# A change to a kernel

A Trainium2 kernel in Tile. Each change is traced through the code before it is run; then its result is given, and at the end why.

## The inputs

From the reference program:

~~~python
D_MODEL = 2048
BATCH = 1
SEQ = 256
DEPTH = 2
N_A_LAYERS = DEPTH // 2
N_B_LAYERS = DEPTH - N_A_LAYERS
SSD_EXPAND = 2
SSD_D_INNER = SSD_EXPAND * D_MODEL
SSD_HEAD_DIM = 64
SSD_N_HEADS = SSD_D_INNER // SSD_HEAD_DIM
SSD_N_GROUPS = 8
SSD_HEADS_PER_GROUP = SSD_N_HEADS // SSD_N_GROUPS
SSD_D_STATE = 128
SSD_CONV_W = 4
SSD_CHUNK = 256
SSD_BC_DIM = SSD_N_GROUPS * SSD_D_STATE
SSD_CONV_DIM = SSD_D_INNER + 2 * SSD_BC_DIM
SSD_IN_DIM = SSD_D_INNER + SSD_CONV_DIM + SSD_N_HEADS
DIL_PATTERNS = ((128, 1), (512, 4), (2048, 16))
DIL_N_GROUPS = len(DIL_PATTERNS)
DIL_HEADS = 8
DIL_HEAD_DIM = 128
DIL_Q_WIDTH = DIL_N_GROUPS * DIL_HEADS * DIL_HEAD_DIM
DIL_OUT_WIDTH = DIL_HEADS * DIL_HEAD_DIM
DIL_IN_DIM = DIL_Q_WIDTH + DIL_OUT_WIDTH
DIL_KV_DIM = 2 * DIL_Q_WIDTH
DIL_BLOCK = 128
DEEPNORM_ALPHA = (2 * DEPTH) ** 0.25
DEEPNORM_BETA = (8 * DEPTH) ** -0.25
LN_EPS = 1e-5
RMS_EPS = 1e-5
kernel_name = "hybrid_yoco_ssd_dilated_alibi_deepnorm"
def setup_inputs(seed: int = 0) -> dict:
    key = jax.random.key(seed)
    ks = jax.random.split(key, 20)
    f32 = jnp.float32
    nA, nB, D = N_A_LAYERS, N_B_LAYERS, D_MODEL
    nrm = lambda k, shp, sc: jax.random.normal(k, shp, f32) * sc
    dt0 = jnp.exp(jax.random.uniform(ks[8], (nA, SSD_N_HEADS), f32,
                                     np.log(1e-3), np.log(1e-1)))
    return {
        "x": nrm(ks[0], (BATCH, SEQ, D), 1.0),
        "c": nrm(ks[1], (BATCH, D), 1.0),
        "ada_w": nrm(ks[2], (DEPTH, D, 3 * D), 0.1 * D ** -0.5),
        "ada_b": nrm(ks[3], (DEPTH, 3 * D), 0.01),
        "ln_g": 1.0 + nrm(ks[4], (DEPTH, D), 0.01),
        "ln_b": nrm(ks[5], (DEPTH, D), 0.01),
        "a_in_w": nrm(ks[6], (nA, D, SSD_IN_DIM), D ** -0.5),
        "a_conv_w": nrm(ks[7], (nA, SSD_CONV_W, SSD_CONV_DIM), SSD_CONV_W ** -0.5),
        "a_conv_b": nrm(ks[9], (nA, SSD_CONV_DIM), 0.01),
        "a_dt_bias": dt0 + jnp.log(-jnp.expm1(-dt0)),
        "a_A_log": jnp.log(jax.random.uniform(ks[10], (nA, SSD_N_HEADS), f32, 1.0, 16.0)),
        "a_D": 1.0 + nrm(ks[11], (nA, SSD_N_HEADS), 0.01),
        "a_norm_g": 1.0 + nrm(ks[12], (nA, SSD_D_INNER), 0.01),
        "a_out_w": nrm(ks[13], (nA, SSD_D_INNER, D), DEEPNORM_BETA * SSD_D_INNER ** -0.5),
        "kv_w": nrm(ks[14], (D, DIL_KV_DIM), D ** -0.5),
        "b_in_w": nrm(ks[15], (nB, D, DIL_IN_DIM), D ** -0.5),
        "b_out_w": nrm(ks[16], (nB, DIL_OUT_WIDTH, D), DEEPNORM_BETA * DIL_OUT_WIDTH ** -0.5),
    }
def setup_inputs(seed=0):
    import zlib
    import numpy as np
    out = dict(_drawn_inputs(seed))
    spreads = {}
    factors = {'ada_b': 6.572, 'ln_g': 4.032, 'ln_b': 3.886, 'a_conv_b': 8.0, 'a_D': 8.0, 'a_norm_g': 8.0}
    for name, (base, spread) in spreads.items():
        noise = np.random.default_rng([zlib.crc32(name.encode()), seed]).standard_normal(out[name].shape)
        drawn = base * np.exp(spread * noise) if base else spread * noise
        out[name] = __import__('jax').numpy.asarray(drawn.astype(out[name].dtype))
    for name, factor in factors.items():
        out[name] = (out[name] * factor).astype(out[name].dtype)
    return out
~~~

## The kernel

This version passes the check below. Parts that the changes do not touch are left out, as marked.

~~~python
from contextlib import ExitStack
import numpy as np
import concourse.bass as bass
import concourse.tile as tile
from concourse import mybir
from concourse._compat import with_exitstack
F32 = mybir.dt.float32
F32R = mybir.dt.float32r
I32 = mybir.dt.int32
AF = mybir.ActivationFunctionType
ALU = mybir.AluOpType
AX = mybir.AxisListType
PSUM = bass.MemoryType.PSUM
DRAM = bass.MemoryType.DRAM
P = 128
L = 256
D = 2048
KT = D // P
DI = 4096
G = 8
HPG = 8
NH = 64
H = 8
NG = 3
ALPHA = 4.0 ** 0.25
EPS = 1e-5
SCALE = 128.0 ** -0.5
NEG = -1.0e30
SLOPES = [2.0 ** (-8.0 * n / 24.0) for n in range(1, 25)]
_SIZES = [("adab", 2 * 3 * 16), ("convw", 48 * 4), ("convb", 48), ("normg", 32),
# ... lines 31 to 35 left out
NPAR = _o
CI, CT, CM, NCONST = 0, 128, 256, 384
CD, CG, NBIAS = 0, 384, 384 + 384 + 256
@with_exitstack
def trunk(ctx, tc, xT, x, c, par, cst, bias, lnrow, ada, wdt, win, wxs, wout, wk, wv, wbin, wbout, out):
    nc = tc.nc
    V, S, T, PO = nc.vector, nc.scalar, nc.tensor, nc.gpsimd
    cons = ctx.enter_context(tc.tile_pool(name="cons", bufs=1))
    wp = ctx.enter_context(tc.tile_pool(name="wp", bufs=3))
    act = ctx.enter_context(tc.tile_pool(name="act", bufs=1))
    sm = ctx.enter_context(tc.tile_pool(name="sm", bufs=2))
    dr = ctx.enter_context(tc.tile_pool(name="dr", bufs=2, space=DRAM))
    mm = ctx.enter_context(tc.tile_pool(name="mm", bufs=4, space=PSUM))
    aux = None
    def bcast(dst, src, off=0):
        nc.sync.dma_start(dst, bass.AP(tensor=src.tensor, offset=src.offset + off,
                                       ap=[[0, P], [1, dst.shape[-1]]]))
    cb_ = cons.tile([P, D], F32, name="cb_")
    NB = OFF["adab"][1]
    adab_ = cons.tile([P, NB], F32, name="adab")
    prm = cons.tile([P, NPAR - NB], F32, name="prm")
    crow = prm[:48, :P + KT]
    nc.scalar.dma_start(crow, c)
    cc = cons.tile([P, NCONST], F32, name="cc")
    def pv(name):
        a, b = OFF[name]
        return prm[:, a - NB:b - NB]
# ... lines 63 to 65 left out
    cons.tile([P, 32], F32, name="pad")
    SHORT, LONG = (16, 16), (0, 0)
    PLACES = ((0, 0), (32, 32), (48, 48), (8, 8), (16, 48), (48, 16), (0, 32), (32, 0), (0, 16), (16, 0), (24, 24), (16, 32))
    def rows(t, b):
        return t.rearrange("(j r) n -> r j n", r=2)[b]
    def load_piece(src):
        raw = wp.tile([P, 1024], F32, name="raw", bufs=6)
        nc.sync.dma_start(raw, src)
        return raw
    def halves_at(off):
        return [wp.tile([P, 1088], F32R, name=n, bufs=4)[:, o:o + 1024] for n, o in zip(("whi", "wlo"), off)]
    def split(raw, into=None, after=None, off=(0, 0)):
        hi, lo = into or halves_at(off)
        copied.append(S.activation(hi, raw, AF.Copy))
        with tc.issue_after(after) if after is not None else ExitStack():
            latest.append(V.tensor_tensor(lo, raw, hi.bitcast(F32), op=ALU.subtract))
        return hi.rearrange("p (k n) -> p k n", k=2), lo.rearrange("p (k n) -> p k n", k=2)
    jobs, latest, copied, pin = [], [], [], [None]
    upcoming, ready, owed = [], [], []
    def settle():
        while owed:
            with tc.issue_after(copied[-1].ins), tc.issue_after(latest[-1].ins):
                owed.pop(0)()
    def first_or(src, q, off=(0, 0)):
        return ready.pop() if ready else split(load_piece(src[q]), off=off)
    def begin_next():
        if upcoming:
            src, q, off = upcoming.pop(0)
            ready.append(split(load_piece(src[q]), off=off))
    def behind_next():
        stack = ExitStack()
        if ready:
            stack.enter_context(tc.issue_after(copied[-1].ins))
            stack.enter_context(tc.issue_after(latest[-1].ins))
        return stack
    def background(n, every=1):
        state[0] += n
        while state[0] >= every and jobs:
            state[0] -= every
            jobs.pop(0)()
    state = [0]
    def cm_piece(src, q, ps, ahi, alo, k0=0, k1=KT, w=None, after=None, ks=(0, 1)):
        hi, lo = w or split(load_piece(src[q]), after=after, off=SHORT)
        for k in ks:
            kt = 2 * q + k
            for n in range(4):
                o = ps[n // 2][:, n % 2, :]
                c_ = slice(n * P, n * P + P)
                first = kt == k0 and n % 2 == 0
                T.matmul(o, hi[:, k, c_], ahi[:, kt, :], start=first, stop=False, skip_group_check=True)
                T.matmul(o, hi[:, k, c_], alo[:, kt, :], start=False, stop=False, skip_group_check=True)
                T.matmul(o, lo[:, k, c_], ahi[:, kt, :], start=False, stop=kt == k1 - 1, skip_group_check=True)
    def acc_pair(pool=None):
        return [(pool or mm).tile([P, 2, L], F32, name="acc") for _ in range(2)]
    def cm_quad(src, ahi, alo, rate=(0, 1), k0=0, off=SHORT):
        ps = acc_pair()
        for q in range(k0 // 2, KT // 2):
            w = first_or(src, q, off)
            if q == KT // 2 - 1:
                begin_next()
            cm_piece(src, q, ps, ahi, alo, k0=k0, w=w)
            background(*rate)
        return ps
    def cm_wide(src, dst, rate=(0, 1), moving=None, later=False, off=SHORT):
        both, high = moving or (lambda kt: xp[:, kt], lambda kt: xhi[:, kt, :])
        ps = acc_pair()
        for q in range(KT // 4):
            w = first_or(src, q, off)
            if q == 1:
                settle()
            if q == KT // 4 - 1:
                begin_next()
            hi, lo = (t.rearrange("p k n -> p (k n)").rearrange("p (k n) -> p k n", k=4) for t in w)
            for k in range(4):
                kt = 4 * q + k
                for n in range(2):
                    T.matmul(ps[n], hi[:, k, n * P:n * P + P], both(kt), start=kt == 0, stop=False,
                             skip_group_check=True)
                for n in range(2):
                    T.matmul(ps[n][:, 0, :], lo[:, k, n * P:n * P + P], high(kt), start=False, stop=kt == KT - 1,
                             skip_group_check=True)
            background(*rate)
        def put():
            for n in range(2):
                S.activation(dst[:, n, :], ps[n][:, 1, :], AF.Copy)
                V.tensor_tensor(dst[:, n, :], ps[n][:, 0, :], dst[:, n, :], op=ALU.add)
        if later:
            owed.append(put)
        else:
            with behind_next():
                put()
    def tiles(ps):
        return [ps[n // 2][:, n % 2, :] for n in range(4)]
    def tm_piece(src, q, ps, ahi, alo, k0=0, k1=KT, w=None):
        tm_mults(q, w or split(load_piece(src[q])), ps, ahi, alo, k0, k1, range(2))
    def tm_mults(q, w, ps, ahi, alo, k0, k1, blocks, cols=slice(0, 512)):
        hi, lo = (t[:, :, cols] for t in w)
        for k in range(2):
            kt = 2 * q + k
            for b in blocks:
                h_, l_ = ahi(kt)[:, b * P:b * P + P], alo(kt)[:, b * P:b * P + P]
                o, part = ps[b][:, cols], cols != slice(0, 512)
                T.matmul(o, h_, hi[:, k, :], start=kt == k0, stop=False, skip_group_check=part)
                T.matmul(o, h_, lo[:, k, :], start=False, stop=False, skip_group_check=part)
                end = T.matmul(o, l_, hi[:, k, :], start=False, stop=kt == k1 - 1, skip_group_check=part)
        return end
    def tm_pair():
        return [mm.tile([P, 512], F32, name="acc") for _ in range(2)]
    def tm_chunk(src, ahi, alo, nk=KT, rate=(0, 1), k0=0, pre=None, split_end=0):
        ps = tm_pair()
        n = nk // 2 - split_end
        for q in range(k0 // 2, n):
            if pre:
                pre(q)
            w = first_or(src, q)
            if q == 1:
                settle()
            if q == nk // 2 - 1:
                begin_next()
            tm_piece(src, q, ps, ahi, alo, k0, nk, w=w)
            background(*rate)
        held = [(q, split(load_piece(src[q]))) for q in range(n, nk // 2)]
        for b in range(2):
            for q, w in held:
                tm_mults(q, w, ps, ahi, alo, k0, nk, (b,))
        return ps
    def split_act(dst_hi, dst_lo, val, hi_engine=None):
        S.activation(dst_hi, val, AF.Copy)
        return V.tensor_tensor(dst_lo, val, dst_hi.bitcast(F32), op=ALU.subtract)
    magic = cons.tile([P, 2], I32, name="magic")
    V.memset(magic, 0x5F3759DF)
    def rsqrt(v, tag):
        y = sm.tile(list(v.shape), F32, name=tag + "y")
        sh = sm.tile(list(v.shape), I32, name=tag + "s")
        V.tensor_scalar(sh, v.bitcast(I32), 1, None, op0=ALU.logical_shift_right)
        V.tensor_tensor(y.bitcast(I32), magic[:, :v.shape[1]], sh, op=ALU.subtract)
        t = sm.tile(list(v.shape), F32, name=tag + "t")
        for _ in range(3):
            V.tensor_tensor(t, y, y, op=ALU.mult)
            V.scalar_tensor_tensor(t, t, -0.5, v, op0=ALU.mult, op1=ALU.mult)
            V.scalar_tensor_tensor(y, t, 1.5, y, op0=ALU.add, op1=ALU.mult)
        return y
    def rsqrt1(v, tag):
        y = sm.tile([P, 1], F32, name=tag + "y", bufs=1)
        t = sm.tile([P, 1], F32, name=tag + "t", bufs=1)
        V.tensor_scalar(y.bitcast(I32), v.bitcast(I32), -0.5, float(0x5F3759DF - (1 << 22) - (1 << 31)),
                        op0=ALU.mult, op1=ALU.add)
        for _ in range(3):
            V.scalar_tensor_tensor(t, y, v, y, op0=ALU.mult, op1=ALU.mult)
            V.scalar_tensor_tensor(y, t, -1.5, y, op0=ALU.add, op1=ALU.mult)
        return y
    KIND = ("shift", "scale", "gate")
    mod = [cons.tile([P, KT, 3], F32, name=f"mod{i}") for i in range(2)]
    gated = [dr.tile([D], F32, name=f"gated{i}", bufs=1) for i in range(2)]
    adab = adab_.rearrange("p (i k j) -> p i k j", i=2, j=3)
    def shift(i, kt):
        return mod[i][:, kt, 0:1]
    def scale(i, kt):
        return mod[i][:, kt, 1:2]
    def ada_load(pool, layer, kind, ct):
        raw = pool.tile([P, D], F32, name="araw", bufs=2)
        nc.sync.dma_start(raw, ada[layer, KIND.index(kind), ct])
        return raw
    def ada_dot(layer, kind, ct, raw):
        j = KIND.index(kind)
        with tc.issue_after(pin[0]) if pin[0] is not None else ExitStack():
            return V.scalar_tensor_tensor(raw, raw, 1.0, cb_, op0=ALU.mult, op1=ALU.mult,
                                   accum_out=mod[layer][:, ct, j:j + 1])
    def ada_bias(layer, kts, kinds):
        m = mod[layer][:, kts, kinds]
        return V.tensor_tensor(m, m, adab[:, layer, kts, kinds], op=ALU.add)
    def gate_out(layer):
        ada_bias(layer, slice(0, KT), slice(2, 3))
        pt = aux.tile([P, 512], F32, name="aux")[:KT, :P]
        T.transpose(pt, mod[layer][:, :, 2], ident)
        row = sm.tile([KT, P], F32, name="row", bufs=1)
        V.tensor_copy(row, pt)
        nc.sync.dma_start(gated[layer].rearrange("(k p) -> k p", p=P), row)
    def queue(pool, cols):
        loaded = [ada_load(pool, *cols[0])]
        def step(i):
            raw = loaded.pop(0)
            if i + 1 < len(cols):
                loaded.append(ada_load(pool, *cols[i + 1]))
            ada_dot(*cols[i], raw)
        jobs.extend(lambda i=i: step(i) for i in range(len(cols)))
    def drain():
        while jobs:
            jobs.pop(0)()
    hp = act.tile([P, 2, KT, L], F32R, name="actT")
    hhi, hlo = hp[:, 0], hp[:, 1]
    slots = ctx.enter_context(tc.tile_pool(name="slots", bufs=1))
    with ExitStack() as cA:
        pa = cA.enter_context(tc.tile_pool(name="pa", bufs=1))
        pxs = cA.enter_context(tc.tile_pool(name="pxs", bufs=2))
        y = [slots.tile([P, 2, 512], F32, name=f"s{g}") for g in range(G)]
        def as_cm(t):
            return t.rearrange("p b n -> p (b n)").rearrange("p (i l) -> p i l", i=4)
        dtT = pa.tile([P, 2, NH], F32, name="dtT")
        vv = pa.tile([P, 128], F32, name="vv")
        cumT = pa.tile([P, 2, NH], F32, name="cumT")
        dec = pa.tile([P, 2, NH], F32, name="dec")
        cumd = dr.tile([64, L], F32, name="cumd", bufs=1)
        with ExitStack() as cS:
            wp1 = cS.enter_context(tc.tile_pool(name="wp1", bufs=2))
            p0 = cS.enter_context(tc.tile_pool(name="p0", bufs=2))
            szt = [p0.tile([P, 2, 512], F32, name="sz") for _ in range(2)]
# ... lines 273 to 277 left out
            def conv(ps, ct, dst):
                w = pv("convw")[:, 4 * ct:4 * ct + 4]
                acc = p0.tile([P, L], F32, name="cacc", bufs=3)
                S.activation(acc, ps, AF.Identity, bias=pv("convb")[:, ct:ct + 1], scale=w[:, 3:4])
                for j in (2, 1, 0):
                    o = 3 - j
                    V.scalar_tensor_tensor(acc[:, o:], ps[:, :L - o], w[:, j:j + 1], acc[:, o:],
                                           op0=ALU.mult, op1=ALU.add)
                S.activation(dst, acc, AF.Silu)
            def bc_conv(g, t):
                for i in range(2):
                    bc[g + i] = p0.tile([P, 2, L], F32, name="bcm", bufs=3)
                    conv(t[2 * i], 32 + g + i, bc[g + i][:, 0, :])
                    conv(t[2 * i + 1], 40 + g + i, bc[g + i][:, 1, :])
            def xs_conv(g, t):
                xs[g] = pxs.tile([P, 4, L], F32, name="xs")
                for i in range(4):
                    conv(t[i], 4 * g + i, xs[g][:, i, :])
            def hh_(kt):
                return hhi[:, kt, :]
            def hl_(kt):
                return hlo[:, kt, :]
            def xs_wide(g):
                xs[g] = pxs.tile([P, 4, L], F32, name="xs")
                for w in range(2):
                    t = xs[g][:, 2 * w:2 * w + 2, :]
                    cm_wide(wxs[2 * g - 4 + w], t, rate=R, moving=(lambda kt: hp[:, :, kt, :], hh_),
                            off=PLACES[2 * g - 4 + w])
                    for n in range(2):
                        conv(t[:, n, :], 4 * g + 2 * w + n, t[:, n, :])
            def product(kind, g, pre=None):
                if kind == "xs" and g > 1:
                    return xs_wide(g)
                src, k0, part = begun.get((kind, g), (None, 0, None))
                if src is None:
                    src = win[{"bc": g // 2, "xs": 4 + g, "z": 6 + g}[kind]]
                if kind == "z":
                    ps = tm_chunk(src, hh_, hl_, rate=R, k0=k0, pre=pre)
                    if g not in sz:
                        sz[g] = p0.tile([P, 2, 512], F32, name="sz")
# ... lines 318 to 322 left out
                    return
                ps = cm_quad(src, hhi, hlo, rate=R, k0=k0, off=BC[g] if kind == "bc" else SHORT)
                t = tiles(ps)
                if part is not None:
# ... lines 327 to 335 left out
            with ExitStack() as c0:
                pe = c0.enter_context(tc.tile_pool(name="pe", bufs=2))
                full = pe.tile([P, P], F32, name="ones", bufs=1)
                V.memset(full, 1.0)
                def warm(n, at, after=None):
                    for _ in range(n):
                        with tc.issue_after(after.ins) if after is not None else ExitStack():
                            after = T.matmul(at[:, 0, :P], full, full, start=True, stop=True)
                    return after
                at = mm.tile([P, 2, L], F32, name="acc")
                last = warm(6, at)
                crow2 = pe.tile([48, P + KT], F32R, name="crow", bufs=1)
                V.tensor_copy(crow2, crow)
                V.tensor_tensor(crow2[32:, :P], crow[32:, :P], crow2[32:, :P].bitcast(F32), op=ALU.subtract)
                with tc.tile_pool(name="ec", bufs=4, space=PSUM) as ec:
                    for n in range(4):
                        cps = ec.tile([P, 512], F32, name="cps")
                        for j in range(4):
                            with tc.issue_after(last.ins):
                                last = T.matmul(cps[:, j * P:j * P + P],
                                                crow2[:, P + 4 * n + j:P + 4 * n + j + 1].to_broadcast([48, P]),
                                                crow2[:, :P], start=True, stop=True)
                        S.activation(cb_[:, 512 * n:512 * n + 512], cps, AF.Silu)
                    last = warm(14, at, last)
                ex = c0.enter_context(tc.tile_pool(name="ex", bufs=4, space=PSUM))
# ... lines 361 to 363 left out
                def fetch():
                    i = len(raws)
                    if i < len(cols):
                        raws.append(ada_load((wp1, pe)[i // 2 % 2], *cols[i]))
                def fetch_x(kt):
                    xts[kt // 2] = pe.tile([P, 2, L], F32, name="xt")
                    (nc.sync if kt else nc.scalar).dma_start(xts[kt // 2], xT[:, kt:kt + 2, :])
                def h_step():
                    _, kind, kt = cols[h_step.i]
                    raw = raws[h_step.i]
                    h_step.i += 1
                    if kind == "scale" and kt % 2 == 0 and 0 < kt < KT - 2:
                        fetch_x(kt + 2)
                    if not kt and kind == "scale":
                        part0 = mod[0][:, 0, 2:3]
                        V.scalar_tensor_tensor(raw[:, :D // 2], raw[:, :D // 2], 1.0, cb_[:, :D // 2], op0=ALU.mult,
# ... lines 380 to 392 left out
                    if kind == "shift":
# ... lines 394 to 397 left out
                        t = pe.tile([P, L], F32, name="htmp")
                        with tc.issue_after(highs[-1]) if 0 < kt < 4 else ExitStack():
                            S.activation(t, xts[kt // 2][:, kt % 2, :], AF.Identity, bias=shift(0, kt),
                                         scale=scale(0, kt))
                        h_step.t, h_step.high = t, S.activation(hhi[:, kt, :], t, AF.Copy)
                        highs.append(h_step.high.ins)
                        late.append(lambda: V.tensor_tensor(hlo[:, kt, :], t, hhi[:, kt, :].bitcast(F32),
                                                            op=ALU.subtract))
# ... lines 406 to 410 left out
                for row in ("b4:0. b6:0. h z2:0. z1:0. b2:0 x1:0 h", "b2:1. x1:1. z1:1. z4:0 h h",
# ... lines 412 to 414 left out
                    for w in row.split():
                        if w == two:
                            n = -2 if sum(o[0] == -2 for o in order) == sum(o[0] == -1 for o in order) else -1
                            order.append((n, sum(o[0] == n for o in order), False))
                        else:
                            order.append((w[:2], int(w[3]), w[-1] == "."))
                order[-5:-5] = [("dt", 0, False), ("dt", 1, False)]
                source = {"dt": wdt, -2: win[0], -1: win[4], **{n: p[0] for n, p in zip(names, begun.values())}}
                pss = {-2: first[0], -1: first[1]}
                pieces = []
                def fetch_piece():
                    if len(pieces) < len(order):
                        k, q, _ = order[len(pieces)]
                        pieces.append(load_piece(source[k][q]))
                def begin_piece(i):
                    pieces.append(wp.tile([P, 1024], F32, name="raw", bufs=6))
                    nc.sync.dma_start(pieces[i][:, :512], source[order[i][0]][order[i][1]][:, :512])
                def end_piece(i):
                    nc.sync.dma_start(pieces[i][:, 512:], source[order[i][0]][order[i][1]][:, 512:])
                begin, done, ended, halves = {}, set(), [], {}
                def plain(i, after):
                    k = order[i][0]
                    begin[k] = 0
                    if k not in pss:
                        pss[k] = acc_pair()
                    for n in range(4):
                        with tc.issue_after(after.ins):
                            after = T.matmul(pss[k][n // 2][:, n % 2, :], pieces[i][:, n * P:n * P + P], plain.t,
                                             start=n % 2 == 0, stop=False, skip_group_check=True)
                    return after
                def high_half(i):
                    halves[i] = halves_at(SHORT)
                    copied.append(S.activation(halves[i][0][:, 512:], pieces[i][:, 512:], AF.Copy))
                def low_half(i):
                    hi, lo = (t[:, 512:] for t in halves[i])
                    latest.append(V.tensor_tensor(lo, pieces[i][:, 512:], hi.bitcast(F32), op=ALU.subtract))
                    halves[i] = [t.rearrange("p (k n) -> p k n", k=2) for t in halves[i]]
                nc.scalar.dma_start(adab_, par[:, :NB])
# ... lines 453 to 485 left out
                with tc.issue_after(latest[-1].ins):
                    pin[0] = late.pop()().ins
                with tc.issue_after(h_step.high.ins), tc.issue_after(pin[0]):
                    high_half(2)
                    low_half(2)
                fetch_piece()
                fetch()
                def dt_piece(q, raw):
                    if q == 0:
                        pss["dt"] = mm.tile([P, 2, L], F32, name="acc")[:, 0, :]
                    pd = pss["dt"]
                    hi, lo = (t.rearrange("p k n -> p (k n)").rearrange("p (k n) -> p k n", n=P) for t in split(raw, off=SHORT))
                    for k in range(8):
                        kt = 8 * q + k
                        T.matmul(pd, hi[:, k, :], hhi[:, kt, :], start=kt == 0, stop=False)
                        T.matmul(pd, hi[:, k, :], hlo[:, kt, :], start=False, stop=False)
                        T.matmul(pd, lo[:, k, :], hhi[:, kt, :], start=False, stop=kt == KT - 1)
                    if q == 0:
                        return
                    row = pe.tile([64, L], F32, name="dtrow", bufs=1)
                    S.activation(row, pd[:64], AF.Identity, bias=pv("dtb")[:64])
                    pt = mm.tile([P, 2, L], F32, name="acc")[:, 0, :128]
# ... lines 508 to 510 left out
                def put_away(k, ps, add):
                    for w in range(2):
                        place = part[k][1][:, w, :] if k[0] == "z" else part[k][1][:, 2 * w:2 * w + 2, :]
                        with tc.issue_after((latest if add else copied)[-1].ins):
                            if add:
                                V.tensor_tensor(place, ps[w], place, op=ALU.add)
                            else:
                                S.activation(place, ps[w], AF.Copy)
                for i, (k, q, ends) in enumerate(order):
# ... lines 520 to 526 left out
                    for j in (i, i + 1):
                        if j < len(order) and j not in halves and order[j][0] != "dt":
                            with tc.issue_after(highs[j // 2 - 1]) if j in (7, 9) else ExitStack():
                                halves[j] = split(pieces[j], after=dots[0] if j == 5 else None,
                                                  off=LONG if str(order[j][0])[0] == "z" else SHORT)
                    while ended:
                        put_away(*ended.pop())
# ... lines 534 to 536 left out
                    z = str(k)[0] == "z"
                    if k in part and k not in begin:
                        begin[k] = 2 * q
                        pss[k] = tm_pair() if z else acc_pair()
# ... lines 541 to 549 left out
                    while h_step.i < min(len(cols), (4, 4, 5, 6, 6, 7, 8, 8)[i] if i < 8 else 4 + (i + 1) * 4 // 7):
                        h_step()
                    while late and h_step.i % 4 == 0:
                        late.pop()()
                while ended:
# ... lines 555 to 557 left out
            aux = cS.enter_context(tc.tile_pool(name="aux", bufs=2, space=PSUM, reuse_waits="tile"))
            aux2 = cS.enter_context(tc.tile_pool(name="aux2", bufs=2, space=PSUM, reuse_waits="tile"))
            px = pe = cS.enter_context(tc.tile_pool(name="px", bufs=2, reuse_waits="tile"))
            R = (1, 10)
            BC = {2: (32, 32), 4: (48, 48), 6: (32, 48)}
            scratch = wp1.tile([P, D], F32, name="araw")
# ... lines 564 to 579 left out
            pc = aux.tile([P, 512], F32, name="aux")[:, :192].rearrange("p (b h) -> p b h", b=3)
            T.matmul(pc[:, 0:2, :], tri, aT, start=True, stop=True)
            T.matmul(pc[:, 2, :], ones, aT[:, 0, :], start=True, stop=True)
            V.tensor_copy(cumT, pc[:, 0:2, :])
            V.tensor_tensor(dec[:, 0, :], pc[:, 2, :], cumT[:, 0, :], op=ALU.subtract)
# ... lines 585 to 587 left out
            pr = aux.tile([P, 512], F32, name="aux")[:64, :L]
# ... lines 589 to 592 left out
            def stage1(g):
                pcb = aux.tile([P, 512], F32, name="aux")[:, :384].rearrange("p (a n) -> p a n", a=3)
                bm, cm_ = bc[g][:, 0, :], bc[g][:, 1, :]
                T.matmul(pcb[:, 0:3:2, :], bm[:, 0:P], cm_, start=True, stop=True)
                T.matmul(pcb[:, 1, :], bm[:, P:L], cm_[:, P:L], start=True, stop=True)
                cb = px.tile([P, 3, P], F32, name="cb")
                V.tensor_tensor(cb[:, 0:2, :], pcb[:, 0:2, :], tri[:, None, :].to_broadcast([P, 2, P]), op=ALU.mult)
                V.tensor_copy(cb[:, 2, :], pcb[:, 2, :])
                segs = []
                for w in range(2):
                    h0 = g * HPG + 4 * w
                    cbc = px.tile([P, 4, 2, P], F32, name="cbc")
                    nc.sync.dma_start(cbc, bass.AP(tensor=cumd.tensor, offset=cumd.offset + h0 * L,
                                                   ap=[[0, P], [L, 4], [P, 2], [1, P]]))
                    seg = px.tile([P, 4, 2, P], F32, name="seg")
# ... lines 608 to 616 left out
                xd = px.tile([P, 2, 512], F32, name="xd", bufs=1)
                for b in range(2):
                    px_ = aux.tile([P, 512], F32, name="aux")
# ... lines 620 to 628 left out
                    if b == 0:
                        xo = px.tile([P, 512], F32, name="xo", bufs=1)
# ... lines 631 to 635 left out
            def stage2(g, segs, xd, cb, xo):
                ss = sm.tile([P, 2], F32, name="ss")
                po = aux.tile([P, 512], F32, name="aux")
                T.matmul(po, cb[:, 2, :], xo, start=True, stop=True)
                V.tensor_tensor(xo.rearrange("p (h e) -> p h e", h=HPG), po.rearrange("p (h e) -> p h e", h=HPG),
                                dec[:, 1, g * HPG:(g + 1) * HPG, None].to_broadcast([P, HPG, 64]), op=ALU.mult)
                V.tensor_tensor(y[g][:, 1, :], xo, y[g][:, 1, :], op=ALU.add)
                for b in range(2):
                    py = aux2.tile([P, 512], F32, name="py")
                    for hh in range(HPG):
                        e_ = slice(64 * hh, 64 * hh + 64)
                        for t_ in (slice(0, 64), slice(64, 128)):
                            T.matmul(py[t_, e_], segs[hh // 4][:, hh % 4, b, t_], xd[:, b, e_], start=True, stop=True)
                    V.tensor_tensor(y[g][:, b, :], py, y[g][:, b, :], op=ALU.add)
                    V.tensor_tensor(y[g][:, b, :], y[g][:, b, :], sz[g][:, b, :], op=ALU.mult)
                    S.activation(py, y[g][:, b, :], AF.Square, accum_out=ss[:, b:b + 1])
                ms = sm.tile([P, 2], F32, name="ms")
                V.tensor_scalar(ms, ss, 1.0 / 512, EPS, op0=ALU.mult, op1=ALU.add)
                return rsqrt(ms, "a")
            def stage3(g, rs):
                for b in range(2):
                    S.activation(y[g][:, b, :], y[g][:, b, :], AF.Copy, scale=rs[:, b:b + 1])
            def firsts(kind, g):
                if kind == "xs" and g > 1:
                    return [(wxs[2 * g - 4 + w], 0, PLACES[2 * g - 4 + w]) for w in range(2)]
                src, k0, _ = begun.get((kind, g), (None, 0, None))
                if src is None:
                    src = win[{"bc": g // 2, "xs": 4 + g, "z": 6 + g}[kind]]
                return [(src, k0 // 2, LONG if kind == "z" else BC[g] if kind == "bc" else SHORT)]
            for g in range(G - 1):
                for kind in ("bc",) * (g % 2) + ("xs", "z"):
# ... lines 667 to 683 left out
            def last_scores(q):
                if q == 2:
                    stage3(G - 2, rs)
                    st1.extend(stage1(G - 1))
            def y_tiles(g):
                for i in range(4):
                    ct = 4 * g + i
                    if i % 2 == 0:
                        pt = aux.tile([P, 512], F32, name="aux").rearrange("p (i l) -> p i l", i=2)
                    for b in range(2):
                        T.transpose(pt[:, i % 2, b * P:b * P + P], y[g][:, b, i * P:i * P + P], ident)
                    w = pv("normg")[:, ct:ct + 1]
                    hi, lo = (t.rearrange("p (r j) -> p r j", r=2) for t in y_to(ct))
                    by_parity = pt[:, i % 2, :].rearrange("p (j r) -> p r j", r=2)
                    S.activation(hi, by_parity, AF.Copy, scale=w)
                    V.scalar_tensor_tensor(lo, by_parity, w, hi.bitcast(F32), op0=ALU.mult, op1=ALU.subtract)
            y_first = []
            def y_to(ct):
                if ct < 4:
                    return [t[:, ct, :] for t in y_first]
                return yhi[ct // 16][:, ct % 16, :], ylo[ct // 4][:, ct % 4, :]
            def last_product(q):
                last_scores(q)
                if q == 5:
                    y_first.extend(pxs.tile([P, 4, L], F32R, name="xs") for _ in range(2))
                    y_tiles(0)
# ... lines 710 to 712 left out
        aux = ctx.enter_context(tc.tile_pool(name="auxb", bufs=2, space=PSUM, reuse_waits="tile"))
        pn = cA.enter_context(tc.tile_pool(name="pn", bufs=1, reuse_waits="tile"))
        yp = act.tile([P, 2, KT, L], F32R, name="actT")
        yhi = [yp[:, 0], yp[:, 1]]
        ylo = {g: pn.tile([P, 4, L], F32R, name=f"ylo{g}") for g in (1, 2, 3, 4, 7, 5, 6)}
        def y_ahead(q):
            if q % 2 == 0 and q // 2 + 1 < G:
                y_tiles(q // 2 + 1)
        pu = ctx.enter_context(tc.tile_pool(name="pu", bufs=1, side="right"))
        u = [pu.tile([P, D], F32, name=f"u{b}") for b in range(2)]
        st = [sm.tile([P, 5, 6], F32, name=f"st{b}", bufs=1) for b in range(2)]
        def residual(n, ps, b, gate_, xres, c=None):
            c = c or slice(512 * n, 512 * n + 512)
            V.tensor_tensor(gate_[1], ps, gate_[0], op=ALU.mult)
            V.scalar_tensor_tensor(u[b][:, c], xres, ALPHA, gate_[1], op0=ALU.mult, op1=ALU.add)
            V.bn_stats(st[b][:, n, :], u[b][:, c])
        def moments(b, k, diag=None):
            mv = sm.tile([P, 2], F32, name=f"e{b}mv", bufs=1)
            V.bn_aggr(mv, st[b][:, 0:k, :])
            if diag is not None:
                V.tensor_scalar(diag, ident, mv[:, 0:1], -1.0, op0=ALU.mult, op1=ALU.mult)
            ve = sm.tile([P, 1], F32, name=f"e{b}ve", bufs=1)
            V.tensor_scalar(ve, mv[:, 1:2], EPS, 0.5, op0=ALU.add, op1=ALU.mult)
            r = rsqrt1(ve, f"e{b}")
            nb = sm.tile([P, 1], F32, name=f"e{b}nb", bufs=1)
            V.scalar_tensor_tensor(nb, mv[:, 0:1], -1.0, r, op0=ALU.mult, op1=ALU.mult)
            return r, nb
# ... lines 740 to 742 left out
        def normalise(b, c0_, c1_):
            (r, nb), cs_ = norm[b], slice(c0_, c1_)
            if c1_ <= 256 if b == 0 and c0_ < 512 else b == 0 or c1_ <= 512:
                S.activation(u[b][:, cs_], u[b][:, cs_], AF.Identity, bias=nb, scale=r)
            else:
                V.tensor_scalar(u[b][:, cs_], u[b][:, cs_], r, nb, op0=ALU.mult, op1=ALU.add)
        def first_weights(q):
            if q % 3 == 2 and q < 12:
                i = q // 3
                into = [slots.tile([P, 1024], F32R, name=f"s{2 * i + j}") for j in range(2)]
                first_v.append(split(load_piece(wv[2 * (i % 2)][i // 2]), into=into))
# ... lines 754 to 756 left out
        for n in range(4):
            ps = tm_chunk(wout[n], lambda kt: y_to(kt)[0], lambda kt: y_to(kt)[1],
                          nk=2 * KT, rate=(1, 4) if n else (1, 2),
                          pre={0: y_ahead, 3: first_weights}.get(n), split_end=4 if n == 3 else 0)
            if n == 0:
# ... lines 762 to 767 left out
            if n in (0, 3):
                spare = (slots.tile([P, 1024], F32, name="s0") if n == 0 else
                         pn.tile([P, D], F32, name="araw", bufs=2))
            gt = spare[:, 0:512]
            bcast(gt, gated[0], 512 * n)
            for b in range(2):
                xr = pn.tile([P, 512], F32, name="xr") if b else spare[:, 512:1024]
# ... lines 775 to 780 left out
    xp = act.tile([P, KT, 2, L], F32R, name="actT")
    xhi, xlo = xp[:, :, 0, :], xp[:, :, 1, :]
    pb = ctx.enter_context(tc.tile_pool(name="pb", bufs=1))
    hx, lx = (lambda kt: xhi[:, kt, :]), (lambda kt: xlo[:, kt, :])
    def x_tile(kt, blocks=(0, 1)):
        c_ = slice(P * blocks[0], P * blocks[-1] + P)
        pt = aux.tile([P, 512], F32, name="aux")[:, :L]
        for b in blocks:
            T.transpose(pt[:, b * P:b * P + P], u[b][:, kt * P:kt * P + P], ident)
        t = pl.tile([P, L], F32, name="xtmp")
        g_, b_ = pv("lng")[:, kt:kt + 1], pv("lnb")[:, kt:kt + 1]
        S.activation(xhi[:, kt, c_], pt[:, c_], AF.Identity, bias=b_, scale=g_)
        V.tensor_scalar(t[:, c_], pt[:, c_], g_, b_, op0=ALU.mult, op1=ALU.add)
        return V.tensor_tensor(xlo[:, kt, c_], t[:, c_], xhi[:, kt, c_].bitcast(F32), op=ALU.subtract)
    def x_quad(b):
        pt = aux.tile([P, 512], F32, name="aux").rearrange("p (k n) -> p k n", k=4)
        t = pl.tile([P, 4, P], F32, name="xq", bufs=1)
        c_ = slice(P * b, P * b + P)
        ln = [(pv("lng")[:, kt:kt + 1], pv("lnb")[:, kt:kt + 1]) for kt in range(4)]
        for kt in range(4):
            T.transpose(pt[:, kt, :], u[b][:, kt * P:kt * P + P], ident)
        for kt, (g_, b_) in enumerate(ln):
            S.activation(xhi[:, kt, c_], pt[:, kt, :], AF.Identity, bias=b_, scale=g_)
        for kt, (g_, b_) in enumerate(ln):
# ... lines 805 to 810 left out
    def place(i, shape):
        return slots.tile(shape, F32, name=f"s{i}") if i < 8 else pb.tile(shape, F32, name=f"b{i}")
    def evict_v(hq, g, ps):
        vt[hq, g] = place(3 * hq + g if hq == 0 else 9 + g, [P, 2, 512])
        with behind_next():
            for b in range(2):
                S.activation(vt[hq, g][:, b, :], ps[b], AF.Copy)
    with ExitStack() as cL:
        pl = cL.enter_context(tc.tile_pool(name="pl", bufs=3))
        vps = [tm_pair(), tm_pair()]
        def high(i, b):
            for k in range(2):
                kt = 2 * (i // 2) + k
                for w in first_v[i]:
                    T.matmul(vps[i % 2][b], hx(kt)[:, b * P:b * P + P], w[:, k, :], start=kt == 0 and w is first_v[i][0],
                             stop=False)
        def low(i, b):
            for k in range(2):
                T.matmul(vps[i % 2][b], lx(2 * (i // 2) + k)[:, b * P:b * P + P], first_v[i][0][:, k, :], start=False,
                         stop=False)
        end, _ = x_quad(0)
        with tc.issue_after(end.ins):
            for n in range(1, 4):
                normalise(0, 512 * n, 512 * n + 512)
        for i in range(4):
            high(i, 0)
        for i in range(4):
            if i == 2:
# ... lines 839 to 842 left out
        for i in range(4):
            high(i, 1)
            if i == 2:
                x_tile(4)
# ... lines 847 to 859 left out
        R = (1, 2)
        pin[0] = latest[-1].ins
        with tc.issue_after(tile4.ins):
            state[0] = 0
            queue(pl, cols1[11:])
            jobs.append(lambda: gate_out(1))
            upcoming.extend((wk[2 * (2 * g + hq) + w], 0, PLACES[6 * hq + 2 * g + w])
                            for hq in range(2) for g in range(NG) for w in range(2))
            upcoming.extend((wv[1 + 2 * g], 0, LONG) for g in range(NG))
            evict_v(0, 2, tm_chunk(wv[4], hx, lx, rate=R))
            for hq in range(2):
                for g in range(NG):
                    kv[hq, g] = place(3 + 3 * hq + g, [P, 4, L])
                    for w in range(2):
                        cm_wide(wk[2 * (2 * g + hq) + w], kv[hq, g][:, 2 * w:2 * w + 2, :], rate=R, later=True,
                                off=PLACES[6 * hq + 2 * g + w])
            for g in range(NG):
                evict_v(1, g, tm_chunk(wv[1 + 2 * g], hx, lx, rate=R))
            drain()
            late = latest[-1].ins
        ada_bias(1, slice(0, KT), slice(0, 2))
        for kt in range(KT):
            t = pl.tile([P, L], F32, name="htmp")
            S.activation(t, xhi[:, kt, :].bitcast(F32), AF.Identity, bias=shift(1, kt), scale=scale(1, kt))
            V.scalar_tensor_tensor(t, xlo[:, kt, :].bitcast(F32), scale(1, kt), t, op0=ALU.mult, op1=ALU.add)
            split_act(xhi[:, kt, :], xlo[:, kt, :], t)
    cQ = ctx.enter_context(ExitStack())
    pc2 = cQ.enter_context(tc.tile_pool(name="pc2", bufs=2))
    aux2 = ctx.enter_context(tc.tile_pool(name="aux3", bufs=2, space=PSUM))
    bs = pc2.tile([P, NBIAS], F32, name="bs", bufs=1)
    nc.sync.dma_start(bs, bias)
    dmat = bs[:, CD:CD + 384]
    gmask = bs[:, CG:CG + 640]
    R = (0, 1)
    def fetch(n):
        if n % 2 == 0:
            t = pc2.tile([P, 1024], F32, name="pT", bufs=1)
            lnr[n] = [t[:, 512 * j:512 * j + 512] for j in range(2)]
        else:
            lnr[n] = [pc2.tile([P, 512], F32, name=f"sc{j}", bufs=1) for j in range(2)]
        for j in range(2):
            bcast(lnr[n][j], lnrow, j * D + 512 * n)
    def weigh(n, b, i):
        if b == 1 and i == 0 and n < 3:
            fetch(n + 1)
        cs_ = slice(512 * n, 512 * n + 512)
        with tc.issue_after(late):
            V.tensor_tensor(u[b][:, cs_], u[b][:, cs_], lnr[n][i], op=(ALU.mult, ALU.add)[i])
    lnr = {}
    state[0] = 0
    jobs.append(lambda: fetch(0))
    jobs.extend(lambda n=n, b=b, i=i: weigh(n, b, i) for n in range(4) for i in range(2) for b in range(2))
    def queries(hq):
        qq = [pc2.tile([P, 4, L], F32, name=f"q{g}") for g in range(NG)]
        upcoming.extend([(wbin[2 * (2 * g + hq) + w], 0, SHORT) for g in range(NG) for w in range(2)][1:])
        for g in range(NG):
            for w in range(2):
                cm_wide(wbin[2 * (2 * g + hq) + w], qq[g][:, 2 * w:2 * w + 2, :], rate=(1, 1),
                        later=(g, w) != (NG - 1, 1))
        return qq
    def attend(hq, qq):
        for i in range(4):
            h = 4 * hq + i
            pT = pc2.tile([P, 4, 2, P], F32, name="pT", bufs=1)
            bi = pc2.tile([P, 640], F32, name="bi", bufs=1)
            for g, c_ in enumerate((slice(0, 384), slice(384, 512), slice(512, 640))):
                V.scalar_tensor_tensor(bi[:, c_], dmat if g == 0 else dmat[:, P:2 * P], SLOPES[g * H + h], gmask[:, c_],
                                       op0=ALU.mult, op1=ALU.add)
            for b in range(2):
                sc = pc2.tile([P, 512], F32, name=f"sc{b}", bufs=1)
                pq = aux.tile([P, 512], F32, name="aux")
                qb = slice(b * P, b * P + P)
                T.matmul(pq[:, 0:L], qq[0][:, i, qb], kv[hq, 0][:, i, :], start=True, stop=True)
                for g in range(1, NG):
                    T.matmul(pq[:, (g + 1) * P:(g + 2) * P], qq[g][:, i, qb], kv[hq, g][:, i, qb], start=True, stop=True)
                two = "p (a n) -> p a n"
                bias_b = (bi[:, P:640].rearrange(two, a=2) if b == 0 else
                          bass.AP(tensor=bi.tensor, offset=bi.offset, ap=[bi.ap[0], [384, 2], [1, 256]]))
                V.scalar_tensor_tensor(sc.rearrange(two, a=2), pq.rearrange(two, a=2), SCALE, bias_b,
                                       op0=ALU.mult, op1=ALU.add)
                nm = sm.tile([P, 1], F32, name="nm")
                V.tensor_reduce(nm, sc, axis=AX.X, op=ALU.max, negate=True)
                den = sm.tile([P, 1], F32, name="den")
                S.activation(sc, sc, AF.Exp, bias=nm, accum_out=den)
                V.reciprocal(den, den)
                V.tensor_scalar(sc, sc, den, None, op0=ALU.mult)
                pp = aux2.tile([P, 512], F32, name="po")
                for k in range(4):
                    T.transpose(pp[:, k * P:k * P + P], sc[:, k * P:k * P + P], ident)
                pp = pp.rearrange("p (k n) -> p k n", k=4)
                S.activation(pT[:, 0:2, b, :], pp[:, 0:2, :], AF.Copy)
                V.tensor_copy(pT[:, 2:4, b, :], pp[:, 2:4, :])
            po = aux2.tile([P, 512], F32, name="po")[:, :L]
            head = slice(i * P, i * P + P)
            for b in range(2):
                T.matmul(po, vt[hq, 0][:, b, head], pT[:, b].rearrange("p b n -> p (b n)"), start=b == 0, stop=False)
            for g in range(1, NG):
                for b in range(2):
                    T.matmul(po[:, b * P:b * P + P], vt[hq, g][:, b, head], pT[:, g + 1, b, :], start=False,
                             stop=g == NG - 1 and b == 1)
            V.tensor_copy(qq[0][:, i, :], po)
    oghi, oglo = ([slots.tile([P, 4, L], F32R, name=f"s{2 * hq + i}") for hq in range(2)] for i in range(2))
    def z_gate(hq, qq):
        for w in range(2):
            c_ = slice(2 * w, 2 * w + 2)
            z = qq[1][:, c_, :]
            cm_wide(wbin[2 * (6 + hq) + w], z, rate=(1, 2))
            S.activation(z, z, AF.Silu)
            V.tensor_tensor(z, qq[0][:, c_, :], z, op=ALU.mult)
            gate_end[:] = [split_act(oghi[hq][:, c_, :], oglo[hq][:, c_, :], z).ins]
    held, gate_end = [], []
    def hold(i, into=None):
        raw = load_piece(wbout[2 + i // 4][i % 4])
        if i >= 4:
            part = raw.rearrange("p (k n) -> p k n", k=2)[:, :, 256:]
            with tc.issue_after(gate_end[0]):
                V.tensor_tensor(part, part, gcol[:, None, :].to_broadcast([P, 2, 256]), op=ALU.mult)
        held.append(split(raw, into=into))
    def hold_in(i, k):
        j = 4 + 2 * i + k
        if j < 12:
            return (slots if j < 8 else pb).tile([P, 1024], F32R, name=("s" if j < 8 else "b") + str(j))
        if i == 5:
            return pc2.tile([P, 1024], F32R, name="q2")
        return pc2.tile([P, 1024], F32R, name=("bs", "pT")[k], bufs=1)
# ... lines 985 to 989 left out
    gcol = pc2.tile([P, 512], F32, name="sc1", bufs=1)[:, :256]
    bcast(gcol, gated[1], D - 256)
    jobs.extend(lambda i=i: hold(i, [hold_in(i, k) for k in range(2)]) for i in range(4))
    for hq in range(2):
        z_gate(hq, qs[hq])
    drain()
    gl = act.tile([P, 2, 2, D], F32, name="actT")
    gt, lnt = gl[:, 0], gl[:, 1]
    og = (lambda kt: oghi[kt // 4][:, kt % 4, :]), (lambda kt: oglo[kt // 4][:, kt % 4, :])
    def join(n, ps, b, i=None, c0=0, c1=512):
        c = slice(512 * n + c0, 512 * n + c1)
        residual(n if i is None else i, ps, b, (gt[:, 0, c], gt[:, 1, c]), u[b][:, c], c)
    def scaled(b, c):
        V.tensor_tensor(u[b][:, c], u[b][:, c], lnt[:, 0, c], op=ALU.mult)
    chunk = [slice(512 * n, 512 * n + 512) for n in range(4)]
    for n in range(2):
        ps = tm_chunk(wbout[n], *og, nk=H)
# ... lines 1007 to 1019 left out
    ps = [tm_pair() for _ in range(2)]
    def last(b, n, cols=slice(0, 512), into=None):
        for q in range(4):
            end = tm_mults(q, held[4 * n + q], into or ps[n], *og, 0, H, (b,), cols)
        return end
    def store(b, c):
        nc.sync.dma_start(rows(out, b)[:, c], u[b][:, c])
    diag = pc2.tile([P, 512], F32, name="sc0", bufs=1)[:, :P]
    eps, sd = sm.tile([P, 1], F32, name="nm"), sm.tile([P, 1], F32, name="den")
# ... lines 1029 to 1032 left out
    def weighed(b, part):
        V.scalar_tensor_tensor(u[b][:, rest], u[b][:, rest], ALPHA, part, op0=ALU.mult, op1=ALU.add)
        V.bn_stats(st[b][:, 4, :], u[b][:, rest])
    def root(b, between):
        mv, ve, y, t = (sm.tile([P, n], F32, name=f"e{b}{k}", bufs=1) for n, k in ((2, "mv"), (1, "ve"), (1, "y"), (1, "t")))
        V.bn_aggr(mv, st[b])
        S.activation(sd, mv[:, 1:2], AF.Sqrt, bias=eps)
        step = between(mv)
        with tc.issue_after(step.ins) if step is not None else ExitStack():
            V.tensor_scalar(ve, mv[:, 1:2], EPS, -0.5, op0=ALU.add, op1=ALU.mult)
        V.reciprocal(y, sd)
        V.scalar_tensor_tensor(t, y, ve, y, op0=ALU.mult, op1=ALU.mult)
        return mv, y, V.scalar_tensor_tensor(y, t, 1.5, y, op0=ALU.add, op1=ALU.mult)
# ... lines 1046 to 1051 left out
    nb0 = sm.tile([P, 1], F32, name="e0nb", bufs=1)
# ... lines 1053 to 1058 left out
    halves = [ps[1], [None, aux2.tile([P, 512], F32, name="po")]]
# ... lines 1060 to 1063 left out
    cen = [(aux if n < 2 else aux2).tile([P, 512], F32, name="aux" if n < 2 else "po") for n in range(3)]
    def plus(n, end):
        with tc.issue_after(end.ins):
            return T.matmul(cen[n], ident, u[1][:, chunk[n]], start=True, stop=False, skip_group_check=n == 2)
    def centre(n, cols=slice(0, 512)):
        c = slice(512 * n + cols.start, 512 * n + cols.stop)
        return T.matmul(cen[n][:, cols], diag, lnt[:, 0, c], start=False, stop=True, skip_group_check=n == 2)
    def between(mv):
        V.tensor_scalar(diag, ident, mv[:, 0:1], -1.0, op0=ALU.mult, op1=ALU.mult)
        return V.scalar_tensor_tensor(u[1][:, chunk[3]], u[1][:, chunk[3]], mv[:, 0:1], lnt[:, 0, chunk[3]],
                                      op0=ALU.subtract, op1=ALU.mult)
# ... lines 1075 to 1089 left out
def _cm(v):
    return v.reshape(-1, P).T
def _pieces(w, ncol=512, k=2):
    K_, N_ = w.shape
    a = w.reshape(K_ // (P * k), k, P, N_ // ncol, ncol)
    return np.ascontiguousarray(a.transpose(3, 0, 2, 1, 4)).reshape(N_ // ncol, K_ // (P * k), P, k * ncol)
def _dt(w):
    a = np.zeros((2, 8, P, P), w.dtype)
    a[..., :64] = w.reshape(2, 8, P, 64)
    return a.transpose(0, 2, 1, 3).reshape(2, P, 1024)
# ... lines 1100 to 1104 left out
    def put(name, a):
        par[:a.shape[0], OFF[name][0]:OFF[name][1]] = a
# ... lines 1107 to 1126 left out
    def mask(delta, win_, dil):
        return np.where((delta >= 0) & (delta % dil == 0) & (delta <= win_), 0.0, NEG)
# ... lines 1129 to 1143 left out
def kernel(**inputs):
# ... lines 1145 to 1148 left out
    laid = _layout(**{k: np.asarray(v) for k, v in inputs.items()})
    nc = _bacc.Bacc("TRN2", target_bir_lowering=False, num_devices=1)
    arrays, args = {}, {}
    for name, a in laid.items():
        a = np.ascontiguousarray(a)
        arrays[f"in_{name}"] = a
        args[name] = nc.dram_tensor(f"in_{name}", a.shape, _mybir.dt.from_np(a.dtype), kind="ExternalInput").ap()
    out = nc.dram_tensor("out", (L, D), _mybir.dt.float32, kind="ExternalOutput").ap()
# ... lines 1157 to 1161 left out
~~~

## The check

Each version is built for the chip and then run in the instruction-level simulator with its race detector on. The run must end, and the outputs must be finite and agree with the reference within bounds. A version can fail by a data race, a semaphore race, a deadlock, NaN or inf, wrong values, a read of memory that it has not written, or a refusal by the build. The simulator fills memory that was never written with NaN and refuses most reads of bytes that still belong to an earlier tile. Tile gives a tile its slot at its first write; tiles of one tag take their slots in the order in which the code first writes them, while other ready work may be reordered; a deadlock over slots is found when the kernel is built.

## Change 1, to the kernel above

~~~diff
--- before.py
+++ after.py
@@ -126,7 +126,7 @@
             cm_piece(src, q, ps, ahi, alo, k0=k0, w=w)
             background(*rate)
         return ps
-    def cm_wide(src, dst, rate=(0, 1), moving=None, later=False, off=SHORT):
+    def cm_wide(src, dst, rate=(0, 1), moving=None, later=False, off=SHORT, turn=(0, 1, 2, 3)):
         both, high = moving or (lambda kt: xp[:, kt], lambda kt: xhi[:, kt, :])
         ps = acc_pair()
         for q in range(KT // 4):
@@ -138,12 +138,10 @@
             hi, lo = (t.rearrange("p k n -> p (k n)").rearrange("p (k n) -> p k n", k=4) for t in w)
             for k in range(4):
                 kt = 4 * q + k
-                for n in range(2):
-                    T.matmul(ps[n], hi[:, k, n * P:n * P + P], both(kt), start=kt == 0, stop=False,
-                             skip_group_check=True)
-                for n in range(2):
-                    T.matmul(ps[n][:, 0, :], lo[:, k, n * P:n * P + P], high(kt), start=False, stop=kt == KT - 1,
-                             skip_group_check=True)
+                for i in turn:
+                    n, half = i % 2, (hi, lo)[i // 2][:, k, i % 2 * P:i % 2 * P + P]
+                    T.matmul(ps[n] if i < 2 else ps[n][:, 0, :], half, (both if i < 2 else high)(kt),
+                             start=kt == 0 and i < 2, stop=kt == KT - 1 and i > 1, skip_group_check=True)
             background(*rate)
         def put():
             for n in range(2):
@@ -915,7 +913,7 @@
         for g in range(NG):
             for w in range(2):
                 cm_wide(wbin[2 * (2 * g + hq) + w], qq[g][:, 2 * w:2 * w + 2, :], rate=(1, 1),
-                        later=(g, w) != (NG - 1, 1))
+                        later=(g, w) != (NG - 1, 1), turn=(0, 1, 3, 2) if hq else (0, 2, 3, 1))
         return qq
     def attend(hq, qq):
         for i in range(4):
~~~

### Trace

1. The diff, hunk by hunk.
- Hunk 1: `cm_wide` gains the keyword `turn=(0, 1, 2, 3)`. It touches no buffer.
- Hunk 2: the two `for n in range(2)` matmul loops become one loop `for i in turn`. It touches `ps[0]` and `ps[1]` (pool `mm`, tag `acc`, [P, 2, L] fp32), `hi`/`lo` (tags `whi`, `wlo`), `both(kt)`, `high(kt)`, and the `start` and `stop` flags.
- Hunk 3: the `cm_wide` call in `queries` passes `turn=(0, 1, 3, 2)` for `hq` = 1 and `(0, 2, 3, 1)` for `hq` = 0. The destinations are `qq[g][:, 2w:2w+2, :]` (tags `q0`..`q2`).

2. Decoding each `i` in the new loop. The slice `i % 2 * P:i % 2 * P + P` parses as `(i % 2) * P`, so it is 0:128 or 128:256.
- i=0: n=0, `hi[:, k, 0:128]`, out `ps[0]`, moving `both(kt)`, start at kt=0, no stop.
- i=1: n=1, `hi[:, k, 128:256]`, out `ps[1]`, moving `both(kt)`, start at kt=0, no stop.
- i=2: n=0, `lo[:, k, 0:128]`, out `ps[0][:, 0, :]`, moving `high(kt)`, no start, stop at kt=15.
- i=3: n=1, `lo[:, k, 128:256]`, out `ps[1][:, 0, :]`, moving `high(kt)`, no start, stop at kt=15.
Each weight piece is 1024 columns viewed as k=4 by 256, so both slices are in range. The operands are float32r in SBUF, and the output is fp32 in PSUM with 512 or 256 columns, within one bank.

3. Bank geometry. One `acc` tile is 2 × 256 × 4 B = 2048 B per partition, exactly one bank. `acc_pair()` yields two live tiles, so `ps[0]` and `ps[1]` lie in different banks, and a `start=True` on one does not clear the bits of the other. All matmuls have M=128 and cover the four quadrants. The Trainium skill, page "PSUM — Partial Sum Buffer", states that a first matmul clears the written-bits over the whole bank and overwrites the elements it addresses, that an unflagged matmul adds where the bit is set and overwrites where it is clear, and that matmuls start and complete in program order on TensorE.

4. Default `turn`, used by `xs_wide`, the `wk` loop and `z_gate`. Do these callers change? The order 0, 1, 2, 3 is hi n=0, hi n=1, lo n=0, lo n=1. The old hi loop had `start=kt == 0, stop=False`; the new line gives `kt == 0 and i < 2` and `i > 1` false. The old lo loop had `start=False, stop=kt == KT - 1`, and the new line gives the same for i=2, 3. The instruction stream for these callers is identical.

5. `hq` = 1, `turn=(0, 1, 3, 2)`.
- kt=0: i=0 starts bank `ps[0]` and writes columns 0..511; i=1 starts `ps[1]` likewise; i=3 adds into `ps[1]` columns 0..255; i=2 adds into `ps[0]` columns 0..255.
- kt=7: no flags, and all four add on set bits.
- kt=15: i=3 and i=2 carry the stop and come last in their banks.
Within each bank the order stays hi then lo, so even the rounding is the same. Only two writes to different banks swap places.

6. `hq` = 0, `turn=(0, 2, 3, 1)`, bank `ps[0]`. At kt=0, i=0 carries `start=True` and i=2 follows it, adding lo·xhi into columns 0..255. The same pair repeats through kt=15, where i=2 closes the group. This bank receives all 32 of its matmuls as before.

7. `hq` = 0, bank `ps[1]`. Does the first write carry the start?
- kt=0, third matmul, i=3: `T.matmul(ps[1][:, 0, :], lo[:, 0, 128:256], xhi[:, 0, :], start=False)`. This is the first write to the tile, with no start.
- kt=0, fourth matmul, i=1: `T.matmul(ps[1], hi[:, 0, 128:256], xp[:, 0], start=True)`. It clears the bank's bits and overwrites columns 0..511, including what i=3 left.
- kt=1 to 14: i=3 then i=1, both adding on set bits, correct.
- kt=15: i=3 carries the stop, then i=1 adds after it.
So `ps[1][:, 0, :]` ends without the term lo(kt=0)·xhi(kt=0), on every schedule. It happens in six calls (g = 0..2, w = 0..1), for destination index 2w+1, that is heads 1 and 3 in every group.

8. What does the unflagged first write meet? The slot is one of four in `mm`, all used many times before by matmuls with M=128. The `acc` users in print right before these calls (`cm_wide`, `tm_chunk`) write all 512 columns, so the bits on columns 0..255 are set when the slot is handed over. The matmul therefore accumulates onto the bytes of the previous `acc` tile. Those bytes are finite, and i=1 overwrites the sum before any reader, so no NaN travels. The simulator follows the written-bits and refuses most reads of bytes that still belong to an earlier tile. An accumulate on a set bit takes the old value as input, which makes this a candidate for that refusal. Whether the simulator counts it as a read, the Trainium skill does not say.

9. Could it be a race instead? The previous tenant's readers are the `S.activation` and `V.tensor_tensor` in `put()`. Tile gives the slot at the first write, now i=3, and that write waits for the release of the earlier tile, whatever its start flag. With `later=True`, the owed `put` is traced by `settle()` at q=1 of the next call. Two pairs are live in four slots as before, and `ps[0]` is still first written before `ps[1]`, so slot order holds and no cycle is added.

10. The add after the stop at kt=15. The same PSUM page says the last-matmul flag has no observable effect and the bits stay set, so i=1 accumulates properly. Every one of these matmuls passes `skip_group_check=True`, which by its name turns off the grouping check on start and stop. `put()` depends on all writers of `ps[1]`, including that last one.

11. Size of the lost term. `lo = raw - hi`, where `hi` is the float32r-rounded copy, so `lo` is the rounding residual of the weight. One of 16 k-tiles loses it, which is about a quarter of the residual's total root-sum-square effect, on half the queries of `hq` = 0. The mantissa width of float32r and the check's bounds are not given. For a residual near 2^-12 relative, the error in q would be below 1e-4 relative. It then passes through softmax, a small `b_out_w` and a gate before the residual sum, and probably stays inside ordinary bounds.

12. Weighing. Steps 4 to 6 close cleanly, and steps 9 and 10 find no race, deadlock or refusal. The fault is the i=3 matmul at kt=0 for `hq` = 0. It comes first in time as an accumulate onto the earlier tile's bytes, on every schedule. The dropped term comes second, certain but small. If the simulator treats the accumulate as a read, the run should stop there. Otherwise the outcome is a pass or slightly wrong values, depending on the bounds. The forecast is the read of another tile's data, with a pass as the next most likely result.

Verdict before the run: it reads memory that it has not written, or goes out of bounds (chance of passing: 36 in 100).

### Result

The version read memory that it had not written, or went out of bounds.

~~~text
RuntimeError: Attempt to read data for psum tensor acc_9376 (id: 215) accessed memory that's potentially conflicting with
  - acc_8968 (line 171, id: 210)
~~~

## Trying a fix

Steps 7 and 8 hold the fault: acc_9376 (id 215) is `ps[1]`, met first by the unflagged i=3 matmul. Its accumulate reads bytes of acc_8968 (id 210), whose line 171 is the return of `tm_pair`. At `kt` 0, i=1 must precede i=3; one line in `cm_wide` ensures this.

~~~diff
--- before.py
+++ after.py
@@ -139,5 +139,5 @@
             for k in range(4):
                 kt = 4 * q + k
-                for i in turn:
+                for i in turn if 0 < kt < KT - 1 else sorted(turn):
                     n, half = i % 2, (hi, lo)[i // 2][:, k, i % 2 * P:i % 2 * P + P]
                     T.matmul(ps[n] if i < 2 else ps[n][:, 0, :], half, (both if i < 2 else high)(kt),
~~~

At `kt` 0 both banks now start with a full 512-column flagged matmul, so no accumulate meets an earlier tile and no low term is lost. At `kt` 15 the low matmul with the stop is last in each bank. The new orders stay for `kt` 1 to 14, on set bits. No tile, slot or space total changes, and sums differ only in rounding. A hidden fault elsewhere is the small remaining risk. Chance of passing: 95 in 100.

The patched version passed the check.

The pass confirms that the refused read is gone; the patched version was not run on a chip. It cures the fault and gives up the new orders at `kt` 0 and 15, also for `hq` = 1, which did not need it. Sorting at `kt` 15 was not tested alone. "i=1 must precede i=3" is too strong: by the written-bit rule a start on i=3, with i=1 unflagged, would also serve; not run.

## Why change 1 failed

The Trainium skill, page "PSUM — Partial Sum Buffer", states that an unflagged matmul adds where the written-bit is set, and the message shows the simulator counting that add as a read of the earlier tile. It names no instruction; the match to `ps[1]` of an `hq` = 0 call follows from the code, since the change leaves no other accumulator whose first matmul lacks the start, and the patched run bears it out. Before the change, the hi loop with `start=kt == 0` came first in each bank.

On a chip the stale sum is overwritten by i=1's start, so it does not travel; the same overwrite drops lo·xhi of kt=0 for heads 1 and 3 in six calls, with no error. That second fault is real, its size not run, and the repaired order removes it too.

The trace in hindsight. The forecast was right, and steps 7 and 8 decided it. Step 9 is false in one point: it names the readers in `put()` as those of the earlier tile, but the message's line 171 lies in `tm_pair()`, so that tile is a `tm_chunk` accumulator, read most likely by the `S.activation` in `evict_v`; its finding of no race does not depend on that. The result settles the doubt of step 8: an accumulate onto an earlier tile's bytes counts as a read. Step 11 rested on a guessed float32r residual of 2^-12 and unprinted bounds; it stays not run. Step 10 inferred the effect of `skip_group_check` from its name. The add after the stop stays untested too, since the patched version sorts the order at `kt` 15.

To carry over. When matmuls into PSUM accumulators are reordered, list per bank, for every order a caller passes, which matmul is issued first on the first k-tile, and check that it is the one carrying `start=True`.
